# A change to a kernel

A Trainium2 kernel in Tile. Each change is traced through the code before it is run; then its result is given, and at the end why.

## The inputs

From the reference program:

~~~python
D_MODEL = 1024
BATCH = 1
SEQ = 256
DEPTH = 2
GRID_W = 64
CTX_LEN = 256
N_MIXERS = 4
HEAD_DIM = 64
ATTN_SCALE = HEAD_DIM ** -0.5
ROPE_THETA = 10000.0
NORM_EPS = 1e-6
Q_BLOCK = 128
N_MOD = 6
DA_HEADS = D_MODEL // (2 * HEAD_DIM)
NA_HEADS = D_MODEL // HEAD_DIM
NA_ROWS_MAX = 8
NA_COLS = 16
LRU_WIDTH = D_MODEL
LRU_BLOCK = 256
LRU_BLOCKS = LRU_WIDTH // LRU_BLOCK
LRU_CONV = 4
LRU_C = 8.0
GQA_Q_HEADS = D_MODEL // HEAD_DIM
GQA_KV_HEADS = GQA_Q_HEADS // 4
D_FF = 4 * D_MODEL
N_FOX = 6
N_DSA = 5
N_SB = 5
N_IDX_HEADS = 8
IDX_DIM = 64
TOPK_MAX = 256
N_MEM = 256
N_CA_HEADS = 4
CA_HEAD_DIM = 128
D_FF_2 = 2816
N_BRANCH = 3
HALF_STEP = 0.5
FGATE_BIAS_OFFSET = 3.0
FOX_W = N_FOX * HEAD_DIM
DSA_W = N_DSA * HEAD_DIM
SB_W = N_SB * HEAD_DIM
CA_W = N_CA_HEADS * CA_HEAD_DIM
IN_SPLITS = (3 * FOX_W, N_FOX, 3 * DSA_W, N_IDX_HEADS * IDX_DIM, IDX_DIM, N_IDX_HEADS, 3 * SB_W, N_BRANCH * D_MODEL)
_drawn_inputs = setup_inputs
def setup_inputs(seed=0):
    out = dict(first_inputs(seed))
    for name, value in second_inputs(seed + 1).items():
        if name != "x":
            out[name + "_2"] = value
    return out
def setup_inputs(seed=0):
    import zlib
    import numpy as np
    out = dict(_drawn_inputs(seed))
    spreads = {}
    factors = {'norm1_g': 6.374,
     'norm2_g': 3.005,
     'a_q_norm_g': 8.0,
     'a_k_norm_g': 8.0,
     'a_lambda_q1': 4.54,
     'a_lambda_k1': 5.833,
     'a_lambda_q2': 4.504,
     'a_lambda_k2': 5.464,
     'a_subln_g': 5.749,
     'b_q_norm_g': 8.0,
     'b_k_norm_g': 8.0,
     'b_rpb': 8.0,
     'ffn1_norm_2': 4.157,
     'mix_norm_2': 2.883,
     'b_fgate_2': 49.704,
     'ca_norm_2': 8.0,
     'mem_norm_2': 8.0,
     'ffn2_norm_2': 5.457,
     'final_norm_2': 7.895}
    for name, (base, spread) in spreads.items():
        noise = np.random.default_rng([zlib.crc32(name.encode()), seed]).standard_normal(out[name].shape)
        drawn = base * np.exp(spread * noise) if base else spread * noise
        out[name] = jnp.asarray(drawn.astype(out[name].dtype))
    for name, factor in factors.items():
        out[name] = (out[name] * factor).astype(out[name].dtype)
    return out
~~~

## The kernel

This version passes the check below. Parts that the changes do not touch are left out, as marked.

~~~python
import math
from contextlib import ExitStack, contextmanager
import numpy as np
import concourse.bass as bass
import concourse.tile as tile
from concourse import mybir
F32 = mybir.dt.float32
F32R = mybir.dt.float32r
BF16 = mybir.dt.bfloat16
I32 = mybir.dt.int32
AF = mybir.ActivationFunctionType
OP = mybir.AluOpType
# ... lines 13 to 15 left out
D = 1024
KD = D // P
# ... lines 18 to 70 left out
class Nothing:
    def __getattr__(self, _):
# ... lines 73 to 75 left out
    def __getitem__(self, _):
# ... lines 77 to 81 left out
class Stream:
    def __init__(self, net, plan, tag, raw, pre, width, queue):
        self.net, self.plan, self.tag, self.raw, self.pre, self.width = net, plan, tag, raw, pre, width
# ... lines 85 to 91 left out
    def more(self):
        if not self.net.dry:
            while self.loaded < min(self.prepped + self.raw, len(self.plan)):
                self.load(self.loaded)
    def load(self, j):
        raw = self.net.t(self.pool, [P, self.width], F32, self.tag + "raw", bufs=self.raw)
        self.raw_t[j] = raw
        for np_, off, dims, src in self.plan[j][0]:
            dst = raw[0:np_, off:off + int(np.prod(dims))]
# ... lines 101 to 106 left out
    def prep(self, j):
        nc = self.net.nc
        raw = self.raw_t.pop(j)
        hi = self.net.t(self.pool, [P, self.width], F32R, self.tag + "hi", bufs=self.pre)
        lo = self.net.t(self.pool, [P, self.width], F32R, self.tag + "lo", bufs=self.pre)
        for np_, a, b in self.plan[j][1]:
            nc.scalar.activation(hi[0:np_, a:b], raw[0:np_, a:b], AF.Copy)
            nc.vector.tensor_tensor(lo[0:np_, a:b], raw[0:np_, a:b], hi[0:np_, a:b].bitcast(F32), op=OP.subtract)
# ... lines 115 to 140 left out
class Net:
# ... lines 142 to 153 left out
    def t(self, pool, shape, dt, tag, bufs=None):
        ring = self.rings.setdefault((id(pool), tag), [pool, 0, []])
        bufs = bufs or 1
        if len(ring[2]) < bufs:
            self.uid += 1
            ring[2].append(pool.tile(shape, dt, tag=f"{tag}_{len(ring[2])}", name=f"{tag}_{self.uid}"))
# ... lines 160 to 177 left out
    def pool(self, name, **kw):
        return self.tc.tile_pool(name=name, bufs=1, reuse_waits="tile", **kw)
    @contextmanager
    def shifted(self, off):
        if self.dry:
            yield
            return
        p = self.tc.cur_priority
        self.tc.cur_priority = p + off
        yield
        self.tc.cur_priority = p
# ... lines 189 to 197 left out
    def rsqrt(self, y, ms):
# ... lines 199 to 203 left out
        nc.vector.tensor_scalar(y.bitcast(I32), y.bitcast(I32), -1.0, MAGIC, op0=OP.mult, op1=OP.add)
        for _ in range(3):
            if w == 1:
                nc.vector.scalar_tensor_tensor(t, y, y, ms, op0=OP.mult, op1=OP.mult)
                nc.vector.tensor_scalar(t, t, -0.5, 1.5, op0=OP.mult, op1=OP.add)
                nc.vector.tensor_tensor(y, t, y, op=OP.mult)
            else:
                nc.vector.tensor_tensor(t, y, y, op=OP.mult)
                nc.vector.scalar_tensor_tensor(t, t, -0.5, ms, op0=OP.mult, op1=OP.mult)
                nc.vector.scalar_tensor_tensor(y, t, 1.5, y, op0=OP.add, op1=OP.mult)
    def rstd(self, ss, w, n):
        ms = self.sm(w)
        self.nc.vector.tensor_scalar(ms, ss, 1.0 / n, EPS, op0=OP.mult, op1=OP.add)
# ... lines 217 to 219 left out
    def rstd_ln(self, ss, w, n):
# ... lines 221 to 224 left out
        nc.vector.tensor_scalar(ms, ss, 1.0 / n, EPS, op0=OP.mult, op1=OP.add)
        nc.vector.tensor_tensor(t, y, y, op=OP.mult)
        nc.vector.scalar_tensor_tensor(t, t, -0.5, ms, op0=OP.mult, op1=OP.mult)
        nc.vector.scalar_tensor_tensor(y, t, 1.5, y, op0=OP.add, op1=OP.mult)
        return y
    def row_rstd(self, X):
# ... lines 231 to 235 left out
        self.nc.vector.tensor_scalar(ms, ss[:, 0:1], ss[:, 1:2], EPS, op0=OP.add, op1=OP.add)
# ... lines 237 to 242 left out
    def split_cols(self, hi, lo, ps, g, b, n):
# ... lines 244 to 247 left out
        else:
            v = self.t(self.bp, [P, n], F32, "shv", bufs=4)
            nc.scalar.activation(hi, ps, AF.Identity, scale=g, bias=b)
            nc.vector.tensor_scalar(v, ps, g, b, op0=OP.mult, op1=OP.add)
# ... lines 252 to 284 left out
    def proj_tm(self, hT, toks, W, c0, n, evac, nk=KD, hold=False):
        hi, lo = hT
        accs = [self.pa() for _ in toks]
# ... lines 288 to 295 left out
        if hold:
            ws = [self.wk(W, k0, kn, c0, n) for k0, kn in steps]
            for i in range(len(toks)):
# ... lines 299 to 302 left out
                evac(i, accs[i])
                self.tick()
                yield
            return
        for k0, kn in steps:
            w = self.wk(W, k0, kn, c0, n)
            for i in range(len(toks)):
                mms(i, k0, kn, w)
                if i == len(toks) - 1:
                    self.done()
                if k0 + kn == nk:
                    evac(i, accs[i])
                self.tick()
                yield
    def fm(self, hT, t0, nt, W, c0, n, outs, st=None):
        hi, lo = hT
        st = st or self.s
        kper = min(KD, st.width // n)
        first = [i == 0 or outs[i][0] is not outs[i - 1][0] for i in range(len(outs))]
        last = [i == len(outs) - 1 or outs[i][0] is not outs[i + 1][0] for i in range(len(outs))]
        for k0 in range(0, KD, kper):
            whi, wlo = st.wk(W, k0, kper, c0, n)
            for f, (bank, o) in enumerate(outs):
                m = min(P, n - f * P)
                fs = slice(f * P, f * P + m)
                for kk in range(kper):
                    k = k0 + kk
                    self.mm3(bank[0:m, o:o + nt], whi[:, kk, fs], wlo[:, kk, fs], hi[:, k, t0:t0 + nt], lo[:, k, t0:t0 + nt],
                             k == 0 and first[f], k == KD - 1 and last[f])
            st.done()
    def out1024(self, lhs, n, W, f0, accs, first, last, evac=None, nxt=None, tail=4):
        hi, lo = lhs
        def mm(i, h, f, w):
            s = slice(h * 512, (h + 1) * 512)
            self.mm3(accs[i][h], hi[:, f, i * P:(i + 1) * P], lo[:, f, i * P:(i + 1) * P], w[0][:, 0, s], w[1][:, 0, s],
                     first and f == 0, last and f == n - 1)
        tail = tail if last else 0
        for f in range(n - tail):
            w = self.wk(W, f0 + f, 1, 0, D)
            for i in range(2):
                for h in range(2):
                    mm(i, h, f, w)
            self.done()
            self.tick()
            yield
        if not last:
            return
        ws = [(f, self.wk(W, f0 + f, 1, 0, D)) for f in range(n - tail, n)]
        trans = None
        for i in range(2):
            for h in range(2):
                for f, w in ws:
                    mm(i, h, f, w)
                    if i and h:
                        self.done()
                with self.tc.high_priority():
                    evac(i, h)
                if i == 1 and h == 0 and trans:
                    trans()
            trans = nxt(i) if nxt else None
            yield
        self.pending = trans
    def run(self, *gens):
        for gen in gens:
            for _ in gen:
                pass
    def chain(self, *gens):
        for gen in gens:
            yield from gen
    def weave(self, a, b, na=1, nb=1):
        live = [a, b]
        while any(live):
            for x, n in ((0, na), (1, nb)):
                for _ in range(n):
                    if live[x] is not None:
                        try:
# ... lines 379 to 384 stand in the diff
            t()
    def pipe(self, units, stages, lags):
        n = len(units)
        st = [{} for _ in units]
        for i in range(n + max(lags)):
            for s, lag in reversed(list(zip(stages, lags))):
                if 0 <= i - lag < n:
                    s(units[i - lag], st[i - lag])
                    yield
    def tap(self, name, tiles):
        if self.dry or name not in self.taps:
            return
        ap = self.taps[name]
        for i, x in enumerate(tiles):
            self.nc.sync.dma_start(ap[i * P:(i + 1) * P], x)
    def build(self):
        with ExitStack() as es:
            pool = lambda name: es.enter_context(self.pool(name))
            self.const = pool("const")
            self.small = pool("small")
            self.work = pool("work")
            wpool = pool("wpool")
            ps = es.enter_context(self.tc.tile_pool(name="psum", bufs=1, space=PSUM))
            self.banks = [self.t(ps, [P, 512], F32, f"bank{i}") for i in range(8)]
            self.split_banks()
            self.dram = es.enter_context(self.tc.tile_pool(name="dr", bufs=1, space=bass.MemoryType.DRAM))
            self.setup(wpool)
            right = ExitStack()
            with self.pool("blk1") as bp:
                self.block1(bp, right)
            with self.pool("blk2") as bp:
                self.block2(bp)
            self.finish()
            right.close()
    def setup(self, wpool):
        nc, A = self.nc, self.A
        tl = lambda shape, tag, dt=F32: self.t(self.const, shape, dt, tag)
        cst = tl([P, C_END], "cst")
        self.cc = lambda o, n: cst[:, o:o + n]
        self.cst = cst
        self.ident = self.cc(C_ID, P)
        self.gcol = tl([P, 112], "gcol")
        self.cs = tl([P, KD, 4], "cs", F32R)
        self.cv = tl([P, 2, KD], "cv")
        self.rc, self.rs = tl([P, 2, 64], "rc"), tl([P, 2, 64], "rs")
        with self.pool("setup") as ph:
            crow = self.t(ph, [16, P], F32, "crow")
            nc.scalar.dma_start(crow[0:8], A["c"].rearrange("o (k p) -> (o k) p", p=P))
            nc.scalar.dma_start(crow[8:16], A["c_ctx"].rearrange("(k p) -> k p", p=P))
            nc.scalar.dma_start(cst, A["shape_constants"])
            self.s.start(wpool)
            pi = self.t(ph, [P, 2], I32, "pi")
            for i in range(2):
                nc.gpsimd.dma_start(pi[:, i:i + 1], A["positions_2"][:, i * P:(i + 1) * P].rearrange("o p -> p o"))
            grow = self.t(ph, [112, P], F32, "grow")
            for i, g in enumerate(GAINS):
                nc.gpsimd.dma_start(grow[i * 16:(i + 1) * 16], A[g].rearrange("l (k p) -> (l k) p", p=P))
            crs = self.t(ph, [16, P], F32, "crs")
            nc.scalar.activation(crs, crow, AF.Silu)
            ps = self.pb()
            nc.tensor.matmul(ps[:, 0:16], crs, self.ident[0:16, 0:16], start=True, stop=True)
            nc.vector.tensor_copy(self.cv, ps[:, 0:16].rearrange("p (w k) -> p w k", w=2))
            for w in range(2):
                src = self.cv[:, w]
                nc.scalar.activation(self.cs[:, :, w], src, AF.Copy)
                nc.vector.tensor_tensor(self.cs[:, :, 2 + w], src, self.cs[:, :, w].bitcast(F32), op=OP.subtract)
            ps = self.pb()
            nc.tensor.matmul(ps[:, 0:112], grow, self.ident[0:112, 0:112], start=True, stop=True)
            nc.vector.tensor_copy(self.gcol, ps[:, 0:112])
            self.rope_tables(ph, pi)
    def gain(self, name, l):
        base = GAINS.index(name) * 16 + l * 8
        return lambda k: self.gcol[:, base + k:base + k + 1]
    def mod_row(self, ph, l, js):
        nc, A = self.nc, self.A
        for h in range(2):
            for j in js:
                M = self.t(ph, [5, 512], F32, "mrow", bufs=2)
                nc.gpsimd.dma_start(M[4:5, :], A["b_mod"][l:l + 1, j * D + h * 512:j * D + (h + 1) * 512])
                ps = self.pf()
                for k0 in range(0, KD, 2):
                    whi, wlo = self.wk(A["w_mod"][l], k0, 2, j * D + h * 512, 512)
                    for kk in range(2):
                        k = k0 + kk
                        nc.tensor.matmul(ps[0:4, :], self.cs[:, k, :], whi[:, kk], start=k == 0, stop=False)
                        nc.tensor.matmul(ps[0:4, :], self.cs[:, k, :], wlo[:, kk], start=False, stop=k == KD - 1)
                    self.done()
                    yield
                nc.vector.tensor_copy(M[0:4, :], ps[0:4, :])
                ps = self.pf()
                for k in range(4):
                    nc.tensor.matmul(ps[:, 2 * k:2 * k + 2], M[:, k * P:(k + 1) * P], self.cst[0:5, C_SELT:C_SELT + 2],
                                     start=True, stop=True)
                self.mod_out(l, j, ps, h * 4, 4)
    def mod_out(self, l, j, ps, k0, nk):
        dst = self.mod[l, j][:, 2 * k0:2 * (k0 + nk)]
        if j not in (1, 4):
            self.nc.vector.tensor_copy(dst, ps[:, 0:2 * nk])
        else:
            base = (0 if j == 1 else 16) + l * 8 + k0
            v = lambda x, w: x.rearrange("p (k w) -> p k w", w=2)[:, :, w]
            for w in range(2):
                self.nc.vector.scalar_tensor_tensor(v(dst, w), v(ps[:, 0:2 * nk], w), 1.0, self.gcol[:, base:base + nk],
                                                    op0=OP.add, op1=OP.mult)
    def mod_sums(self, l, j, ws):
        nc, A = self.nc, self.A
        accs = []
        for w in ws:
            acc = self.t(self.mp, [P, D], F32, "macc", bufs=2)
            nc.gpsimd.memset(acc, 0.0)
            nc.gpsimd.dma_start(acc[0:1, :], A["b_mod"][l:l + 1, j * D:(j + 1) * D])
            accs.append(acc)
        for k in range(KD):
            raw = self.t(self.mp, [P, D], F32, "mraw", bufs=2)
            nc.gpsimd.dma_start(raw, A["w_mod"][l][k * P:(k + 1) * P, j * D:(j + 1) * D])
# ... lines 500 to 507 stand in the diff
                for k in range(KD):
# ... lines 509 to 514 stand in the diff
            for h in range(2):
                ps = self.pb()
                for k in range(4):
                    c = 2 * (4 * h + k) + w
                    self.nc.tensor.matmul(ps[:, k * P:(k + 1) * P], self.mod[l, j][:, c:c + 1].to_broadcast([P, P])
                                          if not self.dry else 0, self.ident, start=True, stop=True)
                self.nc.scalar.activation(self.gate[w][:, h * 512:(h + 1) * 512], ps, AF.Copy)
    def modc(self, l, j, w):
        return lambda k: self.mod[l, j][:, 2 * k + w:2 * k + w + 1]
    def block1(self, bp, right):
        nc, A = self.nc, self.A
        self.bp = bp
        tl = lambda shape, tag, dt=F32: self.t(bp, shape, dt, tag)
        self.mod = {(l, j): tl([P, 16], f"mod{l}{j}") for l in range(2) for j in range(6)}
        hgs = ["a_q_norm_g", "a_k_norm_g", "b_q_norm_g", "b_k_norm_g"]
        hgc = tl([P, 5], "hgc")
        for i, g in enumerate(hgs):
            for s in range(2):
                nc.gpsimd.dma_start(hgc[s * 64:(s + 1) * 64, i:i + 1], A[g].rearrange("o d -> d o"))
        nc.gpsimd.dma_start(hgc[:, 4:5], A["a_subln_g"].rearrange("o d -> d o"))
        self.hgc = hgc
        self.hgs = tl([P, 5], "hgs")
        for i, s in enumerate((0.125, 1.0, 0.125, 1.0, 1.0 - LAM_INIT)):
            nc.vector.tensor_scalar(self.hgs[:, i:i + 1], hgc[:, i:i + 1], s, None, op0=OP.mult)
        self.layer0(right)
    def bias_scratch(self):
        rp = self.A["b_rpb"]
        self.scr = self.t(self.dram, [16, 7, 64, P], F32, "rpbx")
        if not self.dry:
            for h in range(16):
                self.nc.gpsimd.dma_start(self.scr[h], bass.AP(tensor=rp.tensor, offset=rp.offset + (h * 15 + 4) * 31 - 48,
                                                              ap=[[31, 7], [0, 64], [1, P]]))
    def hT_tiles(self, pool, n):
        return (self.t(pool, [P, KD, n], F32R, "hThi"), self.t(pool, [P, KD, n], F32R, "hTlo"))
    def qk_group(self, ph, i, acc, dst, dsel, col, tabs, ticks):
        nc = self.nc
        sq = self.t(ph, [P, 512], F32, "sq", bufs=1)
        qs = self.t(ph, [P, 512], F32, "qs", bufs=3)
        nc.scalar.activation(sq, acc, AF.Square)
        nc.scalar.activation(qs, acc, AF.Copy)
        ss = self.sm(8)
        g3 = lambda x: x.rearrange("p (g d) -> p g d", d=64)
        nc.vector.tensor_reduce(ss, g3(sq), axis=AX, op=OP.add)
        r = self.rstd_ln(ss, 8, 64)
        nc.vector.tensor_tensor(g3(qs), g3(qs), r[:, :, None].to_broadcast([P, 8, 64]) if not self.dry else 0, op=OP.mult)
        if tabs is not None:
            C, S = tabs
            t1 = self.t(ph, [P, 512], F32, "rt", bufs=1)
            g4 = lambda x: x.rearrange("p (g i w) -> p g i w", w=2, i=32)
            bc = lambda x: x[:, None, :].to_broadcast([P, 8, x.shape[-1]]) if not self.dry else 0
            for w in range(2):
                nc.vector.tensor_tensor(g4(t1)[:, :, :, w], g4(qs)[:, :, :, 1 - w],
                                        bc(S.rearrange("p (i w) -> p i w", w=2)[:, :, w]), op=OP.mult)
            nc.vector.tensor_tensor(g3(qs), g3(qs), bc(C), op=OP.mult)
            nc.vector.tensor_tensor(qs, qs, t1, op=OP.add)
        def trans():
            ps = self.pb()
            for j in range(4):
                nc.tensor.transpose(ps[:, j * P:(j + 1) * P], qs[:, j * P:(j + 1) * P], self.ident)
            src = ps.rearrange("p (j t) -> p j t", j=4)
            nc.scalar.activation(dst[:, dsel, i * P:(i + 1) * P], src, AF.Copy, scale=1.0 if col is None else col)
        self.defer(ticks, trans)
    def residual(self, X, acc, gate, h):
        s = slice(h * 512, (h + 1) * 512)
        self.nc.vector.tensor_tensor(acc, acc, gate[:, s], op=OP.mult)
        self.nc.vector.tensor_tensor(X[:, s], X[:, s], acc, op=OP.add)
    def layer0(self, right):
        nc, A = self.nc, self.A
        cc = self.cc
        toks = [0, P, 2 * P, 3 * P]
        src = [A["x"][0, 0:P, :], A["x"][0, P:T, :], A["ctx"][0, 0:P, :], A["ctx"][0, P:T, :]]
        md = lambda l, a, b, i: (self.modc(l, a, i // 2), self.modc(l, b, i // 2))
        with self.pool("l0h") as hp:
            hT = self.hT_tiles(hp, 512)
            with self.pool("l0x") as ph:
                x = [self.t(ph, [P, D], F32, f"x0{i}") for i in range(4)]
                def load_x():
                    for i in range(4):
                        nc.sync.dma_start(x[i], src[i])
                if self.dry:
                    load_x()
                else:
                    self.s.hooks.setdefault(self.RAW + 4, []).append(load_x)
                self.run(self.mod_row(ph, 0, (0, 1)))
                trans = [self.norm_tile(x[i], *md(0, 1, 0, i), hT, toks[i]) for i in range(4)]
                for t in trans:
                    t()
            with self.pool("l0a") as ap_:
                qT = self.t(ap_, [P, 8, 512], F32, "qT")
                kT = self.t(ap_, [P, 8, 512], F32, "kT")
                v = self.t(ap_, [P, 4, D], F32, "v")
                nlam = self.t(ap_, [P, 1], F32, "nlam")
                W = A["a_w_qkv"][0]
                with self.pool("l0q") as ph:
                    rows = self.t(ph, [P, 6, 64], F32, "rows")
                    for i, g in enumerate(["a_q_norm_g", "a_k_norm_g", "a_lambda_q1", "a_lambda_k1", "a_lambda_q2",
                                           "a_lambda_k2"]):
                        nc.gpsimd.dma_start(rows[:, i, :], A[g].to_broadcast([P, 64]))
                    tabs = {}
                    for w, s in ((0, 0.125), (1, 1.0)):
                        for tt in range(2):
                            C = self.t(ph, [P, 64], F32, f"tc{w}{tt}")
                            S = self.t(ph, [P, 64], F32, f"ts{w}{tt}")
                            nc.vector.scalar_tensor_tensor(C, cc(C_COS + tt * 64, 64), s, rows[:, w, :], op0=OP.mult,
                                                           op1=OP.mult)
                            pr = lambda x: x.rearrange("p (i w) -> p i w", w=2)
                            for e in range(2):
                                nc.vector.scalar_tensor_tensor(
                                    pr(S)[:, :, e], pr(cc(C_SIN + tt * 64, 64))[:, :, e], s,
                                    pr(rows[:, w, :])[:, :, 1 - e], op0=OP.mult, op1=OP.mult)
                            tabs[w, tt] = (C, S)
                    lt = self.t(ph, [P, 512], F32, "rt")[:, 0:64]
                    le = self.sm(2)
                    for e in range(2):
                        nc.vector.scalar_tensor_tensor(lt, rows[:, 2 + 2 * e, :], 1.0, rows[:, 3 + 2 * e, :], op0=OP.mult,
                                                       op1=OP.mult, accum_out=le[:, e:e + 1])
                    nc.scalar.activation(le, le, AF.Exp)
                    nc.vector.scalar_tensor_tensor(nlam, le[:, 1:2], -LAM_INIT, le[:, 0:1], op0=OP.add, op1=OP.subtract)
                    def group(w, g, **kw):
                        if w == 2:
                            def evac(i, acc):
                                nc.scalar.activation(v[:, i, g * 512:(g + 1) * 512], acc, AF.Copy)
                        else:
                            def evac(i, acc):
                                lat = i < 2
                                self.qk_group(ph, i, acc, (qT, kT)[w], slice(4 * g, 4 * g + 4),
                                              None if lat else (self.hgs if w == 0 else self.hgc)[:, w:w + 1],
                                              tabs[w, i] if lat else None, 2)
                        return self.proj_tm(hT, toks, W, w * D + g * 512, 512, evac, **kw)
                    self.run(group(0, 0, hold=True), group(1, 0), group(2, 0))
                    self.flush()
                    later_o = []
                    att = self.diff_attention(ph, qT, kT, v, nlam, hT, range(4), later_o, self.pb)
                    self.weave(self.chain(group(0, 1), group(1, 1), group(2, 1)), att, 1, 2)
                    self.flush()
                    for fn in later_o:
                        fn()
                    self.weave(self.diff_attention(ph, qT, kT, v, nlam, hT, range(4, 8), None, self.pa),
                               self.mod_row(ph, 0, (2, 3, 4)), 3, 1)
            xp = right.enter_context(self.pool("xres", side="right"))
            self.X = [self.t(xp, [P, D], F32, f"x{i}") for i in range(2)]
            self.xc_pool = self.pool("xcres", side="right")
# ... lines 657 to 669 stand in the diff
                self.gates(gp, 0, 2, (0, 1))
                def evac(h):
                    def f(i, acc):
                        self.residual(X4[i], acc, self.gate[i // 2], h)
                        if h:
                            t = self.norm_tile(X4[i], *md(0, 4, 3, i), hT, toks[i])
                            self.defer(2, t)
                    return f
                self.run(self.proj_tm(hT, toks, A["a_w_o"][0], 0, 512, evac(0)))
# ... lines 679 to 684 stand in the diff
                for b in range(4):
                    for p_ in range(4):
                        ps = [self.pb() for _ in range(2)]
# ... lines 688 to 693 stand in the diff
                        def mms(i, q, w):
                            for kk in range(2):
                                f = q * 2 + kk
                                self.mm3(accs[i], hid[0][:, f, i * P:(i + 1) * P], hid[1][:, f, i * P:(i + 1) * P],
                                         w[0][:, kk], w[1][:, kk], f == 0, f == 7)
                        if not lastb:
                            for q in range(4):
                                w = self.wk(A["w_mlp2"][0], b * 8 + q * 2, 2, h * 512, 512)
                                for i in range(4):
                                    mms(i, q, w)
# ... lines 704 to 710 stand in the diff
                                    mms(i, q, ws[q])
                                    if i == 3:
                                        self.done()
                                with self.tc.high_priority():
                                    self.residual(X4[i], accs[i], self.gate[i // 2], h)
                                self.tick()
                                self.defer(1, self.norm_tile(X4[i], *md(1, 1, 0, i), hT, toks[i]))
            self.tap("l0", X4)
            mp.close()
            self.layer1(hT)
    def relu2(self, ph, hid, f, ps, n):
        nc = self.nc
        r = self.t(ph, [P, n], F32, "mr", bufs=2)
        s = self.t(ph, [P, n], F32, "ms", bufs=2)
        nc.scalar.activation(r, ps[:, 0:n], AF.Relu)
        nc.scalar.activation(s, r, AF.Square)
        nc.vector.tensor_copy(hid[0][:, f, :], s)
        nc.vector.tensor_tensor(hid[1][:, f, :], s, hid[0][:, f, :].bitcast(F32), op=OP.subtract)
    def diff_attention(self, ph, qT, kT, v, nlam, oT, heads, later, bank):
        nc = self.nc
        units = [(qt, h) for qt in range(4) for h in heads]
        o_t = {}
        def A_(u, st):
            qt, h = u
            k0, nk = (0, 512) if qt < 2 else (256, 256)
            st["nk"], st["k0"] = nk, k0
            p = self.t(ph, [P, 2, 512], F32, "p", bufs=2)
            mx, sums = self.sm(2), self.sm(2)
            S = [bank() for _ in range(2)]
            for m in range(2):
                r = slice(m * 64, (m + 1) * 64)
                nc.tensor.matmul(S[m][:, 0:nk], qT[r, h, qt * P:(qt + 1) * P], kT[r, h, k0:k0 + nk], start=True, stop=True)
            for m in range(2):
                nc.vector.tensor_reduce(mx[:, m:m + 1], S[m][:, 0:nk], axis=AX, op=OP.max, negate=True)
                nc.scalar.activation(p[:, m, 0:nk], S[m][:, 0:nk], AF.Exp, bias=mx[:, m:m + 1], accum_out=sums[:, m:m + 1])
            inv, c = self.sm(2), self.sm()
            nc.vector.reciprocal(inv, sums)
            nc.vector.scalar_tensor_tensor(c, inv[:, 1:2], nlam, sums[:, 0:1], op0=OP.mult, op1=OP.mult)
            nc.vector.scalar_tensor_tensor(p[:, 0, 0:nk], p[:, 1, 0:nk], c, p[:, 0, 0:nk], op0=OP.mult, op1=OP.add)
            st["p"], st["r"] = p, inv[:, 0:1]
        def B_(u, st):
            nk = st["nk"]
            ps = self.pb()
            for c in range(nk // P):
                nc.tensor.transpose(ps[:, c * P:(c + 1) * P], st["p"][:, 0, c * P:(c + 1) * P], self.ident)
            pT = self.t(ph, [P, 512], F32, "pT", bufs=2)
            nc.scalar.activation(pT[:, 0:nk], ps[:, 0:nk], AF.Copy)
            st["pT"] = pT
        def C_(u, st):
            qt, h = u
            ps = self.pb()
            n = st["nk"] // P
            for c in range(n):
                nc.tensor.matmul(ps[:, 0:P], st["pT"][:, c * P:(c + 1) * P], v[:, st["k0"] // P + c, h * P:(h + 1) * P],
                                 start=c == 0, stop=c == n - 1)
            if h % 4 == 0:
                o_t[0] = (self.t(ph, [P, 512], F32, "o", bufs=4), self.sm(4))
            o, ss = o_t[0]
            st["o"] = o
            j = h % 4
            junk = self.t(ph, [P, P], BF16, "oj")
            nc.scalar.activation(junk, ps[:, 0:P], AF.Square, scale=st["r"], accum_out=ss[:, j:j + 1])
            nc.scalar.activation(o[:, j * P:(j + 1) * P], ps[:, 0:P], AF.Copy, scale=st["r"])
            if j == 3:
                r = self.rstd_ln(ss, 4, P)
                o3 = o.rearrange("p (h e) -> p h e", e=P)
                nc.vector.tensor_tensor(o3, o3, r[:, :, None].to_broadcast([P, 4, P]) if not self.dry else 0, op=OP.mult)
        def D_(u, st):
            qt, h = u
            if h % 4 != 3:
                return
            def go():
                ps = self.pb()
                for j in range(4):
                    nc.tensor.transpose(ps[:, j * P:(j + 1) * P], st["o"][:, j * P:(j + 1) * P], self.ident)
                s3 = ps.rearrange("p (j t) -> p j t", j=4)
# ... lines 787 to 793 left out
    def layer1(self, hT):
# ... lines 795 to 798 left out
        with self.pool("l1o") as op_:
            oT = (self.t(op_, [P, KD, 256], F32R, "o1hi"), self.t(op_, [P, KD, 256], F32R, "o1lo"))
            with self.pool("l1a") as ap_:
# ... lines 802 to 804 left out
                W = A["b_w_qkv"][0]
                with ExitStack() as es:
                    pe = es.enter_context(self.pool("l1e"))
                    def group(w, g, **kw):
                        if w == 2:
                            def evac(i, acc):
                                nc.scalar.activation(v[:, i, g * 512:(g + 1) * 512], acc, AF.Copy)
                        else:
                            def evac(i, acc):
                                self.qk_group(pe, i, acc, (qT, kT)[w], slice(4 * g, 4 * g + 4),
                                              (self.hgs if w == 0 else self.hgc)[:, 2 + w:3 + w], None, 2)
                        return self.proj_tm(hT, toks if w else toks[:2], W, w * D + g * 512, 512, evac, **kw)
                    self.run(group(1, 0, hold=True))
                    self.xc_pool.__exit__(None, None, None)
                    ph = es.enter_context(self.pool("l1q"))
                    self.run(group(0, 0), group(2, 0))
                    self.flush()
                    self.weave(self.chain(group(1, 1), group(0, 1), group(2, 1)),
                               self.nb_attention(ph, qT, kT, v, oT, range(8)), 1, 1)
                    self.flush()
                    accs = [[self.pa(), None] for _ in range(2)]
                    self.split_banks(b=[2, 3, 4, 5, 6])
                    Wo = A["b_w_o"][0]
                    def wo(i, h, k, w):
                        for kk in range(2):
                            t = slice(i * P, (i + 1) * P)
                            self.mm3(accs[i][h], oT[0][:, k + kk, t], oT[1][:, k + kk, t], w[0][:, kk], w[1][:, kk],
                                     k + kk == 0, k + kk == KD - 1)
                    def wo_part(h, k0):
                        for k in (k0, k0 + 2):
                            w = self.wk(Wo, k, 2, h * 512, 512)
                            for i in range(2):
# ... lines 837 to 839 left out
                                yield
                    self.weave(self.nb_attention(ph, qT, kT, v, oT, range(8, 16)), wo_part(0, 0), 2, 1)
            self.split_banks(a=[2, 3, 0, 1])
            with self.pool("l1g") as gp:
                self.gates(gp, 1, 2, (0,))
                for i in range(2):
                    accs[i][1] = self.pa()
                self.run(wo_part(1, 0))
# ... lines 848 to 862 left out
        with self.pool("l1m") as ph:
            self.gates(ph, 1, 5, (0,))
            hid = (self.t(ph, [P, 16, 256], F32R, "hidh"), self.t(ph, [P, 16, 256], F32R, "hidl"))
            accs = [[self.pa() for _ in range(2)] for _ in range(2)]
            for b in range(2):
# ... lines 868 to 872 left out
                self.run(self.out1024(hid, 16, A["w_mlp2"][1], b * 16, accs, b == 0, b == 1, lambda i, h: self.residual(
                    X[i], accs[i][h], self.gate[0], h)))
        self.tap("l1", X)
    def nb_attention(self, ph, qT, kT, v, oT, heads):
# ... lines 877 to 880 left out
        def load_bias(h):
# ... lines 882 to 887 left out
            for q in range(2):
                nc.gpsimd.tensor_tensor(b[:, q], b[:, q], self.cc(C_COL, 256), op=OP.add)
            bias_t[h] = b
        def A_(u, st):
# ... lines 892 to 899 left out
            nc.vector.tensor_tensor(S[:, 0:256], S[:, 0:256], bias_t[h][:, qt], op=OP.add)
# ... lines 901 to 930 left out
    def block2(self, bp):
# ... lines 932 to 942 left out
        for l in range(2):
            with self.pool("mem", side="right") as ph:
                with self.shifted(1000):
# ... lines 946 to 957 left out
    def rope_tables(self, ph, pi):
# ... lines 959 to 969 left out
        for n in range(8):
# ... lines 971 to 973 left out
            nc.vector.scalar_tensor_tensor(ang, kf, -part, ang, op0=OP.mult, op1=OP.add)
# ... lines 975 to 982 left out
    def mem_kv(self, ph, l):
# ... lines 984 to 996 left out
        hTm = (self.t(ph, [P, KD, 256], F32R, "hmhi"), self.t(ph, [P, KD, 256], F32R, "hmlo"))
        hi, lo = hTm
        g = self.gain("mem_norm_2", l)
        for k2 in range(KD // 2):
# ... lines 1001 to 1009 left out
        W = A["ca_w_kv_2"][l]
# ... lines 1011 to 1014 left out
        for c in range(2):
            ps = self.pf()
            for k0 in range(0, KD, 2):
                whi, wlo = st.wk(W, k0, 2, 512 + c * 256, 256)
                for i in range(2):
                    for kk in range(2):
                        k = k0 + kk
                        self.mm3(ps[:, i * 256:(i + 1) * 256], hi[:, k, i * P:(i + 1) * P], lo[:, k, i * P:(i + 1) * P],
                                 whi[:, kk], wlo[:, kk], k == 0 and i == 0, k == KD - 1 and i == 1)
                st.done()
            nc.scalar.activation(self.vm[:, :, c * 256:(c + 1) * 256], ps.rearrange("p (i c) -> p i c", i=2), AF.Copy)
    def ffn(self, Wgu, Wd, nxt):
# ... lines 1027 to 1029 left out
        with self.pool("ffn") as ph:
# ... lines 1031 to 1043 left out
            accs = [[self.pa() for _ in range(2)] for _ in range(2)]
            def evac(i, h):
                x = self.X[i][:, h * 512:(h + 1) * 512]
                nc.vector.scalar_tensor_tensor(x, accs[i][h], 0.5, x, op0=OP.mult, op1=OP.add)
            self.run(self.out1024(hid, n, Wd, 0, accs, True, True, evac, nxt))
    def add_x(self, accs):
        def evac(i, h):
            x = self.X[i][:, h * 512:(h + 1) * 512]
            self.nc.vector.tensor_tensor(x, x, accs[i][h], op=OP.add)
        return evac
    def gates_gen(self, hT, W, tg):
        for g in range(6):
            yield from self.proj_tm(hT, [0, P], W, O_GATE + g * 512, 512, lambda i, acc: self.nc.scalar.activation(
                tg[:, i, g * 512:(g + 1) * 512], acc, AF.Tanh, scale=0.5))
    def mixer(self, l, nxt):
        nc, A = self.nc, self.A
        hT = self.hT2
        W = A["w_in_2"][l]
# ... lines 1062 to 1065 left out
        with self.pool("mixo") as op_:
            oT = [(self.t(op_, [P, 3, 256], F32R, f"oh{b}"), self.t(op_, [P, 3, 256], F32R, f"ol{b}")) for b in range(3)]
            with self.pool("mixa") as ap_:
# ... lines 1069 to 1077 left out
                with self.pool("mixq") as ph:
# ... lines 1079 to 1082 left out
                    def to(dst, b, n):
                        return lambda i, acc: nc.scalar.activation(dst[:, i, b:b + n], acc[:, 0:n], AF.Copy)
                    for b in range(2):
                        self.run(self.proj_tm(hT, [0, P], W, O_DSA + b * 480, 480, to(rd, b * 480, 480), hold=b == 0))
                    for b in range(2):
                        self.run(self.proj_tm(hT, [0, P], W, O_IDX + b * 292, 292, to(ri, b * 292, 292)))
                    def rope(i, src, n, o):
# ... lines 1090 to 1096 left out
                        nc.vector.tensor_tensor(y, y, t, op=OP.add)
# ... lines 1098 to 1119 left out
                    def fv(i, acc):
                        nc.scalar.activation(vf[:, i, :], acc[:, 0:384], AF.Copy)
                        nc.vector.tensor_tensor(lf[:, i, :], acc[:, 384:390], bf, op=OP.add)
                    self.run(self.proj_tm(hT, [0, P], W, O_FOX + 768, 390, fv))
                    self.run(self.proj_tm(hT, [0, P], W, O_SB + 640, 320, to(vs, 0, 320)))
# ... lines 1125 to 1136 left out
                    hi, lo = self.s.get([(P, o * 512, (KD, 64), W[:, O_SB + b:O_SB + b + 64].rearrange("(k p) c -> p k c", p=P))
                                       for o, b in ((0, 256), (1, 576))], [(P, 0, 1024)])
                    ps = self.pb()
                    for o, (dst, s) in enumerate(((qs, 0.125), (ks, 1.0))):
                        v = lambda x: x[:, o * 512:(o + 1) * 512].rearrange("p (k c) -> p k c", k=KD)
                        for k in range(KD):
                            self.mm3(ps[0:64, o * 256:o * 256 + 256], v(hi)[:, k], v(lo)[:, k], hT[0][:, k], hT[1][:, k],
                                     k == 0, k == KD - 1)
# ... lines 1145 to 1149 left out
                gates = self.gates_gen(hT, W, tg)
                with self.pool("mixs") as ph:
                    self.weave(self.mix_attention(ph, qf, kf, vf, lf, qs, ks, vs, qd, kd, vd, qi, ki, wi, oT), gates, 1, 1)
            with self.pool("mixm") as ph:
# ... lines 1154 to 1162 left out
                for h in range(2):
                    cs = slice(h * 512, (h + 1) * 512)
                    for b in range(3):
                        accs = [self.pa() for _ in range(2)]
# ... lines 1167 to 1175 left out
                        for i in range(2):
                            acc = accs[i]
                            for k0, n, r, (hi, lo) in parts:
                                for kk in range(n):
# ... lines 1180 to 1182 left out
                                    self.mm3(acc, oT[b][0][r, k, ts_], oT[b][1][r, k, ts_], hi[r, ws_], lo[r, ws_],
# ... lines 1184 to 1187 left out
                            if b == 0:
                                nc.vector.scalar_tensor_tensor(m[i][:, cs], g, 1.0, acc, op0=OP.add, op1=OP.mult)
                            else:
                                t = self.t(ph, [P, 512], F32, "mt", bufs=2)
                                nc.vector.scalar_tensor_tensor(t, g, 1.0, acc, op0=OP.add, op1=OP.mult)
                                nc.vector.tensor_tensor(m[i][:, cs], m[i][:, cs], t, op=OP.add)
# ... lines 1194 to 1197 left out
                accs = [[self.pa() for _ in range(2)] for _ in range(2)]
                out = self.out1024(hT, KD, A["w_out_2"][l], 0, accs, True, True, self.add_x(accs), nxt)
                for _ in range(2):
                    next(out)
                self.flush()
                merged(1, 1)
                self.run(out)
    def mix_attention(self, ph, qf, kf, vf, lf, qs, ks, vs, qd, kd, vd, qi, ki, wi, oT):
# ... lines 1206 to 1270 left out
        def foxA(u, st):
# ... lines 1272 to 1276 left out
            nc.vector.tensor_tensor(x, cb[:, 0:384], caus, op=OP.add)
            S = qk2(qf, kf, h)
            for i, s in enumerate((slice(0, P), slice(P, 384))):
                nc.vector.scalar_tensor_tensor(x[:, s], S[:, s], c[:, i, h:h + 1], x[:, s], op0=OP.add, op1=OP.add)
            softmax2(x, st)
        def dsaA(u, st):
# ... lines 1283 to 1285 left out
            nc.vector.tensor_tensor(x, S[:, 0:384], sel, op=OP.add)
# ... lines 1287 to 1304 left out
        def sbB(u, st):
# ... lines 1306 to 1311 left out
            nc.vector.tensor_tensor(lb, lb, ps[:, 0:384], op=OP.add)
# ... lines 1313 to 1317 left out
        def idxA(u, st):
# ... lines 1319 to 1321 left out
            for h0 in range(0, 8, 4):
                Ss = [self.pb() for _ in range(2)]
# ... lines 1324 to 1328 left out
                for e in range(2):
                    rl = self.t(ph, [P, 512], F32, "rl", bufs=1)
                    nc.scalar.activation(rl[:, 0:2 * nk], Ss[e][:, 0:2 * nk], AF.Relu)
                    for n in range(2):
# ... lines 1333 to 1337 left out
                        else:
                            nc.vector.scalar_tensor_tensor(score[:, o], y, w, score[:, o], op0=OP.mult, op1=OP.add)
# ... lines 1340 to 1342 left out
            nc.vector.tensor_tensor(score[:, d], score[:, d], low, op=OP.add)
        def topk(u, st):
# ... lines 1345 to 1347 left out
            for _ in range(2):
                nc.vector.max(out=m8, in_=score[:, o])
                nc.vector.match_replace(out=score[:, o], in_to_replace=m8, in_values=score[:, o], imm_value=TAKEN)
        def selA(u, st):
            nc.vector.tensor_scalar(sel, score, TAKEN, None, op0=OP.is_equal)
            nc.vector.tensor_scalar(sel, sel, -NEG, NEG, op0=OP.mult, op1=OP.add)
            nc.vector.tensor_tensor(sel, sel, caus, op=OP.add)
# ... lines 1355 to 1358 left out
        tops = [("top", i) for i in (0, 1) for _ in range(4)]
# ... lines 1360 to 1372 left out
    def cross(self, l, nxt):
# ... lines 1374 to 1376 left out
        with self.pool("ca") as ph:
# ... lines 1378 to 1413 left out
            st = [{} for _ in range(4)]
# ... lines 1415 to 1424 left out
            accs = [[self.pa() for _ in range(2)] for _ in range(2)]
            first = self.out1024((oT[0][:, 0:2], oT[1][:, 0:2]), 2, A["ca_w_o_2"][l], 0, accs, True, False)
            B_(2, st[2])
            next(first)
            B_(3, st[3])
            next(first)
            for h in range(2, 4):
                C_(h, st[h])
            self.run(first)
            self.run(self.out1024((oT[0][:, 2:4], oT[1][:, 2:4]), 2, A["ca_w_o_2"][l], 2, accs, False, True,
# ... lines 1435 to 1473 left out
~~~

## The check

Each version is built for the chip and then run in the instruction-level simulator with its race detector on. The run must end, and the outputs must be finite and agree with the reference within bounds. A version can fail by a data race, a semaphore race, a deadlock, NaN or inf, wrong values, a read of memory that it has not written, or a refusal by the build. The simulator fills memory that was never written with NaN and refuses most reads of bytes that still belong to an earlier tile. Tile gives a tile its slot at its first write; tiles of one tag take their slots in the order in which the code first writes them, while other ready work may be reordered; a deadlock over slots is found when the kernel is built.

## Change 1, to the kernel above

~~~diff
--- before.py
+++ after.py
@@ -379,6 +379,9 @@
                             next(live[x])
                         except StopIteration:
                             live[x] = None
+    def behind(self, n):
+        for _ in range(n):
+            next(self.back, None)
     def settle(self):
         t, self.pending = self.pending, None
         if t:
@@ -500,8 +503,12 @@
             for h in range(2):
                 s = slice(h * 512, (h + 1) * 512)
                 for w, acc in zip(ws, accs):
-                    nc.vector.scalar_tensor_tensor(acc[:, s], raw[:, s], self.cv[:, w, k:k + 1], acc[:, s], op0=OP.mult,
-                                                   op1=OP.add)
+                    ins = nc.vector.scalar_tensor_tensor(acc[:, s], raw[:, s], self.cv[:, w, k:k + 1], acc[:, s],
+                                                         op0=OP.mult, op1=OP.add)
+                    if not (h or w):
+                        self.tc.keep_in_program_order(ins)
+            if k < KD - 1:
+                yield
         with self.tc.high_priority():
             ps = self.pf()
             for w in range(2):
@@ -509,6 +516,7 @@
                     nc.tensor.matmul(ps[:, 2 * k + w:2 * k + w + 1], accs[w % len(accs)][:, k * P:(k + 1) * P],
                                      self.cc(C_ONE, 1), start=True, stop=True)
             self.mod_out(l, j, ps, 0, KD)
+        yield
     def gates(self, pool, l, j, ws):
         self.gate = [self.t(pool, [P, D], F32, f"gate{w}") for w in ws]
         for w in ws:
@@ -657,13 +665,6 @@
             xcp = self.xc_pool.__enter__()
             self.Xc = [self.t(xcp, [P, D], F32, f"xc{i}") for i in range(2)]
             X4 = self.X + self.Xc
-            mp = ExitStack()
-            self.mp = mp.enter_context(self.pool("modp"))
-            with self.shifted(500):
-                self.mod_sums(0, 5, (0, 1))
-            for j in range(6):
-                with self.shifted(1000 + 500 * j):
-                    self.mod_sums(1, j, (0, 1) if j < 2 else (0,))
             for i in range(4):
                 nc.sync.dma_start(X4[i], src[i])
             with self.pool("gates") as gp:
@@ -679,6 +680,10 @@
                 self.run(self.proj_tm(hT, toks, A["a_w_o"][0], 512, 512, evac(1), hold=True))
                 self.tap("l0a", X4)
             self.flush()
+            mp = ExitStack()
+            self.mp = mp.enter_context(self.pool("modp"))
+            self.back = self.chain(self.mod_sums(0, 5, (0, 1)),
+                                   *[self.mod_sums(1, j, (0, 1) if j < 2 else (0,)) for j in range(6)])
             with self.pool("l0m") as ph:
                 self.gates(ph, 0, 5, (0, 1))
                 hid = (self.t(ph, [P, 8, 512], F32R, "hidh"), self.t(ph, [P, 8, 512], F32R, "hidl"))
@@ -688,6 +693,7 @@
                         self.fm(hT, 0, 512, A["w_mlp1"][0], (b * 8 + p_ * 2) * P, 256, [(x, 0) for x in ps])
                         for f in range(2):
                             self.relu2(ph, hid, p_ * 2 + f, ps[f], 512)
+                        self.behind(2 if b == 0 else 3)
                     for h in range(2):
                         accs = [self.pa() for _ in range(4)]
                         lastb = b == 3 and h == 1
@@ -704,7 +710,9 @@
                                     if q == 3:
                                         self.residual(X4[i], accs[i], self.gate[i // 2], h)
                                 self.done()
+                            self.behind(2)
                         else:
+                            self.run(self.back)
                             ws = [self.wk(A["w_mlp2"][0], b * 8 + q * 2, 2, h * 512, 512) for q in range(4)]
                             for i in range(4):
                                 for q in range(4):
~~~

### Trace

1. The hunks, in order.
- Hunk 1 adds `behind(n)`, which advances `self.back` by `n` steps, with a `None` default at exhaustion.
- Hunk 2, in `mod_sums`: the first vector accumulate of each `k` (h = 0, w = 0) is passed to `keep_in_program_order`; a `yield` follows each `k` below 7. Tags `macc`, `mraw` are touched.
- Hunk 3 adds a `yield` at the end of `mod_sums`, after `mod_out`, so it is now a generator.
- Hunk 4 removes the `modp` pool and the seven direct `mod_sums` calls that stood before the `gates` pool.
- Hunk 5 opens `modp` after `self.flush()` and builds `self.back` from `mod_sums(0, 5, ...)` and the six layer-1 calls.
- Hunk 6 calls `self.behind(2 if b == 0 else 3)` after each `p_`.
- Hunk 7 calls `self.behind(2)` after each non-last `h`, and `self.run(self.back)` before the last one.

2. `behind` itself. `next(self.back, None)` on an exhausted generator returns `None`, so too many steps do no harm. Nothing in `mod_sums` takes a weight from `self.s`: its loads are `nc.gpsimd.dma_start(raw, ...)`. The planned order of the weight stream is therefore not altered by the interleaving.

3. Step count per generator. k = 0 to 6 each yield once, giving 7. The eighth `next` runs k = 7, skips the inner `yield` because `k < KD - 1` is false, issues the `ps` matmuls and `mod_out`, then stops at the final `yield`. One generator takes 8 steps; seven take 56.

4. Steps offered. For b = 0: 4 × 2 = 8 in the `p_` loop, then 2 × 2 = 4 in the `h` loop. For b = 1 and b = 2: 12 + 4 = 16 each. For b = 3: 12, then 2 for h = 0, then `self.run(self.back)`. Before that drain 12 + 16 + 16 + 14 = 58 steps have been offered, above 56. All `mod[1, j]` writes are thus issued before `self.norm_tile(X4[i], *md(1, 1, 0, i), ...)` in the last block. That read closes.

5. When `mod[0, 5]` is written. The first generator needs 8 steps, and b = 0 gives exactly 8 across p_ = 0 to 3. Its `mod_out(0, 5, ps, 0, KD)` is issued at the end of the fourth trip, p_ = 3. j = 5 is not in (1, 4), so the write is `self.nc.vector.tensor_copy(dst, ps[:, 0:2 * nk])`, over columns 0 to 15 of `mod05`.

6. Who reads `mod[0, 5]` first? The new text runs `self.back = self.chain(...)`, then `with self.pool("l0m") as ph:`, then `self.gates(ph, 0, 5, (0, 1))`. Building `self.chain(...)` runs no body, since `chain` contains `yield from` and each `mod_sums(...)` call now merely creates a generator. No `behind` stands between that assignment and the `gates` call. At the call, zero of the eight steps have run.

7. Does `gates` read at once? It is a plain function with no `yield`. For w = 0, h = 0, k = 0, c = 2·(0 + 0) + 0 = 0, and it issues `self.nc.tensor.matmul(ps[:, k * P:(k + 1) * P], self.mod[l, j][:, c:c + 1].to_broadcast([P, P]) ..., self.ident, ...)`. The middle trip w = 0, h = 1, k = 3 reads c = 14; the last, w = 1, h = 1, k = 3, reads c = 15. All sixteen columns of `mod05` are read, and nothing is deferred.

8. Could another writer have filled `mod05`? `self.mod` is created in `block1` by `tl([P, 16], f"mod{l}{j}")`, with a tag of its own. The other route to `mod_out` is `mod_row`, called with `(0, 1)` and with `(2, 3, 4)` for layer 0. Neither includes 5. In the earlier version the writer was `self.mod_sums(0, 5, (0, 1))`, run to completion before the first `gates` call; hunk 4 removed it. No printed write to `mod05` precedes the read.

9. Could dependency tracking turn the read into one that waits for the later copy? The dependencies come from access history in program order. The matmul comes first, so the later `tensor_copy` is a write after a read: it is placed behind the matmul rather than before it. Priorities do not cross that edge, and `with self.tc.high_priority()` around the copy cannot help. Moreover `mod05` gets its slot at its first write, and here its first access is a read, with no write to give it bytes. So the read is of a tile never written on every schedule.

10. Remaining places: `macc`. Two-w generators take two tiles of `bufs=2`; the next generator takes them again only after the earlier `ps` matmuls were issued, and both are written by `nc.gpsimd.memset(acc, 0.0)` and then the row-0 DMA before the first accumulate. The one-w generators after j = 1 use `accs[w % len(accs)]`, hence `accs[0]` for both columns. This closes.

11. `mraw` with `bufs=2`: each `k` writes by DMA before the vector reads. At most one suspended generator exists, and every read of a `raw` tile is issued in the same step as its load. The operands of `scalar_tensor_tensor` are all SBUF fp32, and `self.cv[:, w, k:k + 1]` is a [P, 1] scalar, as before. Legal.

12. PSUM banks. `behind` in the `p_` loop comes after both `relu2` calls have consumed `ps`; in the `h` loop it comes after the residuals. `mod_sums` takes its bank by `self.pf()`. The split of banks is left out, so the sharing of that bank cannot be settled further; no held accumulator is open at either call, so an ordinary reuse is ordered by access history.

13. `modp` space. It was open together with `l0m` in the earlier version, and still is; its four 4 KiB slots, 16 KiB, do not grow. It is opened later, after `l0m`'s predecessor `gates` closed. `mp.close()` comes after `self.run(self.back)` drained the chain. Closed. `keep_in_program_order` is a builder call whose body is not printed; the verdict does not rest on it.

14. Weighing. The only fault found is the read of `mod05` by the layer-0 MLP `gates` before `mod_sums(0, 5)` has taken a single step. It is certain, independent of schedule. Were the read let through, NaN-filled bytes would enter `self.gate` and, by `residual`, `X4`; the unwritten read is met before that. The forecast is a failure as a read of memory never written, with NaN as the less likely label.

Verdict before the run: it reads memory that it has not written, or goes out of bounds (chance of passing: 3 in 100).

### Result

The version read memory that it had not written, or went out of bounds.

~~~text
RuntimeError: Attempt to read data for sbuf tensor mod05_33_155 (id: 30) accessed memory that's potentially conflicting with
  - crow_15_89 (line 159, 
~~~

## Trying a fix

Steps 6 to 9 found this fault: `mod05_33_155` (id 30) is `self.mod[0, 5]`, read by `gates` unwritten. `crow_15_89`, with line 159, is the setup tile whose old bytes it meets; there the message is cut. `gates` must follow the eight b = 0 steps.

~~~diff
--- before.py
+++ after.py
@@ -686,5 +686,4 @@
                                    *[self.mod_sums(1, j, (0, 1) if j < 2 else (0,)) for j in range(6)])
             with self.pool("l0m") as ph:
-                self.gates(ph, 0, 5, (0, 1))
                 hid = (self.t(ph, [P, 8, 512], F32R, "hidh"), self.t(ph, [P, 8, 512], F32R, "hidl"))
                 for b in range(4):
@@ -695,4 +694,6 @@
                             self.relu2(ph, hid, p_ * 2 + f, ps[f], 512)
                         self.behind(2 if b == 0 else 3)
+                    if b == 0:
+                        self.gates(ph, 0, 5, (0, 1))
                     for h in range(2):
                         accs = [self.pa() for _ in range(4)]
~~~

Four trips of two steps finish `mod_sums(0, 5)`, so its copy precedes the sixteen-column read, and `gates` precedes the first residual that uses `self.gate`. The step total stays 58 against 56, and the `l0m` tiles are the same, allocated in another order. `gates` takes a `pb` bank four times, after both `relu2` calls. The remaining risk is a later fault that the first refusal hid, such as a scheduling conflict around `keep_in_program_order`, whose body is not printed. Chance of passing: 84 in 100.

The patched version passed the check.

The run confirms that placing `gates` after the fourth `p_` trip removes the refusal; the patched version was not run on a chip. The patch cures the fault. It keeps every `behind` step and gives up only the early place of the `gates` call. "the eight b = 0 steps" means those of the `p_` loop; `behind(2)` adds four more in the `h` loop. No other printed place needs mending.

## Why change 1 failed

The deciding rule comes from the check: most reads of bytes that still belong to an earlier tile are refused, and this matmul's read is one of them. The order of issue decides whether that happens, and a generator issues nothing until it is advanced. Before the change `mod_sums` was a plain function, and its call for layer 0, j = 5 ran to the end before `gates` was reached.

A chip would be harmed too (not run): the instruction order itself has the matmul use stale bytes as gate values, and they enter `X4` through `residual`.

The trace in hindsight. The trace reached the cause properly; steps 6 to 8 decided it. The recount holds: 7 × 8 = 56 steps needed, 12 + 16 + 16 + 14 = 58 offered, four 4 KiB slots.

Two claims are off. Step 14 says "NaN-filled bytes would enter `self.gate`"; the message shows that the bytes overlap an earlier tile, which was written by DMA, so at least part would be stale data. Step 9 says that no write had given `mod05` its bytes; the message shows that the read had an address all the same, over bytes of `crow_15_89`. Its conclusion that nothing had written the tile before the read stands. Step 12 left the `pf` bank open because the body of `split_banks` is left out; the patched version keeps that interleaving and passes, which settles it for the simulator only. No second fault showed.

To carry over. When a direct call becomes a generator advanced in steps, find the first reader of each tile it writes and count the steps taken before that read. Building the chain counts as zero.
